# A change to a kernel

A Trainium2 kernel in Tile. Each change is traced through the code before it is run; then its result is given, and at the end why.

## The inputs

From the reference program:

~~~python
D_MODEL = 1024
BATCH = 1
SEQ = 2048
DEPTH = 1
CTX_LEN = 256
GRID_W = 64
MIX_W = D_MODEL
A_W = MIX_W // 2
A_GROUPS = 4
A_GROUP_DIM = A_W // A_GROUPS
A_CHUNK = 128
ROWS_PER_CHUNK = A_CHUNK // GRID_W
B_W = MIX_W - A_W
B_HEADS = 4
B_HEAD_DIM = B_W // B_HEADS
CONV_K = 3
GDN_CHUNK = 64
N_EXPERTS = 16
EC_CAPACITY = 2
EXPERT_FF = 1024
N_MOD = 6
NORM_EPS = 1e-6
COL_QKV = 3 * B_W
N_STATE_COLS = COL_QKV + 4 * B_HEADS
COL_Z_END = N_STATE_COLS + B_W
IN_COLS = COL_Z_END + 2 * A_W
kernel_name = "hybrid_gmlp_gdn_ec_dit_layer"
_drawn_inputs = setup_inputs
def setup_inputs(seed: int = 0) -> dict:
    key = jax.random.key(seed)
    ks = jax.random.split(key, 24)
    f32 = jnp.float32
    nrm = lambda k, shape, s: jax.random.normal(k, shape, f32) * s
    dt = jnp.exp(jax.random.uniform(ks[10], (DEPTH, 2, B_HEADS), f32, np.log(1e-3), np.log(1e-1)))
    return {
        "x": nrm(ks[0], (BATCH, SEQ, D_MODEL), 1.0),
        "c": nrm(ks[1], (BATCH, D_MODEL), 1.0),
        "ctx": nrm(ks[2], (BATCH, CTX_LEN, D_MODEL), 1.0),
        "c_ctx": nrm(ks[3], (D_MODEL,), 1.0),
        "w_mod": nrm(ks[4], (DEPTH, D_MODEL, N_MOD * D_MODEL), 0.5 * D_MODEL ** -0.5),
        "b_mod": nrm(ks[5], (DEPTH, N_MOD * D_MODEL), 0.02),
        "norm1_g": 1.0 + nrm(ks[6], (DEPTH, D_MODEL), 0.05),
        "norm2_g": 1.0 + nrm(ks[7], (DEPTH, D_MODEL), 0.05),
        "w_in": nrm(ks[8], (DEPTH, D_MODEL, IN_COLS), D_MODEL ** -0.5),
        "conv_w": nrm(ks[9], (DEPTH, CONV_K, COL_QKV), CONV_K ** -0.5),
        "a_log": jnp.log(jax.random.uniform(ks[11], (DEPTH, 2, B_HEADS), f32, 1.0, 16.0)),
        "dt_bias": dt + jnp.log(-jnp.expm1(-dt)),
        "gdn_norm_g": 1.0 + nrm(ks[12], (DEPTH, B_HEAD_DIM), 0.05),
        "gm_norm_g": 1.0 + nrm(ks[13], (DEPTH, A_W), 0.05),
        "gm_ws": nrm(ks[14], (DEPTH, A_GROUPS, A_CHUNK, A_CHUNK), A_CHUNK ** -0.5),
        "gm_bs": 1.0 + nrm(ks[15], (DEPTH, A_GROUPS, A_CHUNK), 0.1),
        "w_out": nrm(ks[16], (DEPTH, MIX_W, D_MODEL), MIX_W ** -0.5),
        "w_router": nrm(ks[17], (DEPTH, D_MODEL, N_EXPERTS), D_MODEL ** -0.5),
        "b_router": nrm(ks[18], (DEPTH, N_EXPERTS), 0.01),
        "w_gate": nrm(ks[19], (DEPTH, N_EXPERTS, D_MODEL, EXPERT_FF), D_MODEL ** -0.5),
        "w_up": nrm(ks[20], (DEPTH, N_EXPERTS, D_MODEL, EXPERT_FF), D_MODEL ** -0.5),
        "w_down": nrm(ks[21], (DEPTH, N_EXPERTS, EXPERT_FF, D_MODEL), EXPERT_FF ** -0.5),
        "final_norm_g": 1.0 + nrm(ks[22], (D_MODEL,), 0.05),
    }
def setup_inputs(seed=0):
    import zlib
    import numpy as np
    out = dict(_drawn_inputs(seed))
    spreads = {}
    factors = {'ctx': 8.0,
     'c_ctx': 8.0,
     'b_mod': 2.671,
     'norm1_g': 3.112,
     'norm2_g': 4.986,
     'gdn_norm_g': 7.818,
     'gm_norm_g': 6.926,
     'gm_bs': 3.569,
     'b_router': 8.0}
    for name, (base, spread) in spreads.items():
        noise = np.random.default_rng([zlib.crc32(name.encode()), seed]).standard_normal(out[name].shape)
        drawn = base * np.exp(spread * noise) if base else spread * noise
        out[name] = jnp.asarray(drawn.astype(out[name].dtype))
    for name, factor in factors.items():
        out[name] = (out[name] * factor).astype(out[name].dtype)
    return out
~~~

## The kernel

This version passes the check below. Parts that the changes do not touch are left out, as marked.

~~~python
from contextlib import ExitStack
import concourse.bass as bass
import concourse.tile as tile
from concourse import mybir
from concourse._compat import with_exitstack
F32 = mybir.dt.float32
F32R = mybir.dt.float32r
BF = mybir.dt.bfloat16
I32 = mybir.dt.int32
U16 = mybir.dt.uint16
AF = mybir.ActivationFunctionType
OP = mybir.AluOpType
AX = mybir.AxisListType
PS = bass.MemoryType.PSUM
DR = bass.MemoryType.DRAM
P = 128
D = 1024
# ... lines 18 to 21 left out
NC = 2
NT = NL + NC
NE = 16
# ... lines 25 to 29 left out
def bcast_rows(ap, n, parts=P):
    return bass.AP(tensor=ap.tensor, offset=ap.offset, ap=[[0, parts], [1, n]])
@with_exitstack
def layer_kernel(ctx, tc, x, c, cx, c_ctx, w_mod, b_mod, norm1_g, norm2_g, w_in, conv_w, a_log, dt_bias,
# ... lines 34 to 49 left out
    def etile(shape, dt, name):
        return cst2.tile(shape, dt, name=name)
    def dtile(shape, dt, name):
        return dram.tile(shape, dt, name=name)
    jp = ctile([P, P], F32, "jp")
    nc.gpsimd.iota(jp, pattern=[[1, P]], base=0, channel_multiplier=-1, allow_small_or_imprecise_dtypes=True)
    ident = ctile([P, P], F32, "ident")
    nc.vector.tensor_scalar(ident, jp, 0.0, None, op0=OP.is_equal)
    tri = etile([P, 2, P], F32, "tri")
    nc.vector.tensor_scalar(tri[:, 0, :], jp, 0.0, None, op0=OP.is_ge)
    nc.vector.tensor_scalar(tri[:, 1, :], jp, 0.0, None, op0=OP.is_le)
    negm = etile([P, 2, P], F32, "negm")
# ... lines 62 to 67 left out
    pblk_i = etile([P, 1], I32, "pblk_i")
    nc.vector.tensor_scalar(pblk_i, pid, 5, 1, op0=OP.arith_shift_right, op1=OP.bitwise_and)
    pblk = etile([P, 1], F32, "pblk")
    nc.vector.tensor_copy(pblk, pblk_i)
    cblk = etile([P, 2, 32], F32, "cblk")
    nc.gpsimd.iota(cblk, pattern=[[1, 2], [0, 32]], base=0, channel_multiplier=0,
                   allow_small_or_imprecise_dtypes=True)
    m64 = etile([P, 2, 32], F32, "m64")
    nc.vector.tensor_scalar(m64, cblk, pblk, None, op0=OP.is_equal)
    pe_i = etile([P, 1], I32, "pe_i")
    nc.vector.tensor_scalar(pe_i, pid, 3, None, op0=OP.arith_shift_right)
    pe = etile([P, 1], F32, "pe")
# ... lines 80 to 91 left out
        nc.gpsimd.tensor_scalar(cand[:, :, j], step, float(-(j + 1) if j < 3 else 0), 0.5 if j == 2 else 0.0,
                                op0=OP.mult, op1=OP.add)
    nc.gpsimd.tensor_scalar(cand[:, 0, :], cand[:, 0, :], float(HI0), None, op0=OP.add)
    nc.gpsimd.tensor_scalar(cand[:, 7, :], cand[:, 7, :], float(LO0), None, op0=OP.add)
    cK = ctile([P, 3], BF, "cK")
    nc.vector.memset(cK, 0.0)
    nc.vector.memset(cK[:, 2:3], 224.0)
    siob = ctile([P, 256], BF, "siob")
    nc.gpsimd.iota(siob, pattern=[[1, 256]], base=0, channel_multiplier=0, allow_small_or_imprecise_dtypes=True)
# ... lines 101 to 111 stand in the diff
    kv_d = [dtile([P, 4 if t >= NC else 3, 512], F32, f"kv{t}") for t in range(NT)]
    kk_d = [dtile([P, 2, 512], F32, f"kk{t}") for t in range(NT)]
    gn_d = dtile([2, NT * H, P], F32, "gn")
    rows = etile([P, P], F32, "rows")
    nc.vector.memset(rows, 0.0)
    gm_row = etile([P, 512], F32, "gm_row")
    al_row = etile([P, 8], F32, "al_row")
    dt_row = etile([P, 8], F32, "dt_row")
    br_row = etile([P, NE], F32, "br_row")
    w_rt = etile([P, KT, NE], F32, "w_rt")
    AB = etile([P, NT, 16], F32, "AB")
    cols = etile([P, P], F32, "cols")
    modc = etile([P, 48, 2], F32, "modc")
    G1 = etile([P, 2, KT], F32, "G1")
    GC = etile([P, 2, NT * H], F32, "GC")
    EGC = etile([P, 2, NT * H], F32, "EGC")
    EGK = etile([P, 2, NT * H], F32, "EGK")
    ETO = etile([P, 2, NT * H], F32, "ETO")
    NBET = etile([P, 2, NT * H], F32, "NBET")
    RQ = etile([P, NL, H], F32, "RQ")
    RQ2 = etile([P, NL, H], F32, "RQ2")
    KSS = etile([P, NT, H], F32, "KSS")
    half = ctile([P, 8], F32, "half")
    nc.vector.memset(half, 0.5)
    wsT = etile([P, 4, P], F32, "wsT")
    nhalf = ctile([P, 8], F32, "nhalf")
    nc.vector.memset(nhalf, -0.5)
    def rpow(pool, src, n, mul, add, name, np_=P, out=None):
# ... lines 140 to 144 left out
    def load_w(raw_pool, pool, src, lo_eng=None, stage=None, parts=1, cast=False):
# ... lines 146 to 149 left out
        for s in range(0, 512, 256):
# ... lines 151 to 157 left out
            for k in range(0, KT, KT // parts):
                ks = slice(k, k + KT // parts)
                if not cast:
                    nc.scalar.activation(wh[:, ks, s:s + 256], raw[:, ks], AF.Copy)
                (lo_eng or nc.vector).tensor_tensor(wl[:, ks, s:s + 256], raw[:, ks],
                                                    wh[:, ks, s:s + 256].bitcast(F32), op=OP.subtract)
# ... lines 164 to 172 left out
    with ExitStack() as pa:
        wka = pa.enter_context(tc.tile_pool(name="wka", bufs=2))
        wk = pa.enter_context(tc.tile_pool(name="wkA", bufs=2))
        ps_x = pa.enter_context(tc.tile_pool(name="psxA", bufs=2, space=PS))
        ps_p = pa.enter_context(tc.tile_pool(name="pspA", bufs=3, space=PS))
        ps_t = pa.enter_context(tc.tile_pool(name="pstA", bufs=2, space=PS))
        ps_k = pa.enter_context(tc.tile_pool(name="pskA", bufs=1, space=PS))
# ... lines 180 to 183 left out
        cps = ps_k.tile([P, 512], F32, name="kps")
        nc.tensor.transpose(cps[:, 0:16], crow, ident[0:16, 0:16])
        nc.vector.tensor_copy(cols[:, 0:16], cps[:, 0:16])
        def load_rows():
            nc.sync.dma_start(rows[16:64], b_mod.rearrange("o (k p) -> (o k) p", p=P))
            nc.sync.dma_start(rows[64:72], norm1_g.rearrange("o (k p) -> (o k) p", p=P))
            nc.sync.dma_start(rows[72:80], norm2_g.rearrange("o (k p) -> (o k) p", p=P))
            nc.sync.dma_start(rows[80:84], gm_bs.rearrange("o k p -> (o k) p"))
            nc.sync.dma_start(rows[84:120], conv_w.rearrange("o a (k p) -> (o a k) p", p=P))
            nc.sync.dma_start(rows[120:121], bcast_rows(gdn_norm_g, P, 1))
            rps = ps_k.tile([P, 512], F32, name="kps")
            nc.tensor.transpose(rps[:, :P], rows, ident)
            nc.vector.tensor_copy(cols[:, 16:P], rps[:, 16:P])
        def load_x(src, n):
            xt = wka.tile([P, D], F32, name="aF" if callable(src) else "xt", bufs=1 if callable(src) else 2)
# ... lines 199 to 202 left out
            junk = wka.tile([P, D], BF, name="junk", bufs=1)
            ssq = wk.tile([P, 1], F32, name="ssq")
            nc.scalar.activation(junk[:n], xt[:n], AF.Square, accum_out=ssq[:n])
            r = rpow(wk, ssq, 1, 1.0 / D, EPS, "rx", n)
# ... lines 207 to 209 left out
        nc.vector.tensor_copy(sc2, cols[:, 0:16].rearrange("p (w k) -> p k w", w=2))
        s4 = wk.tile([P, KT, 4], F32R, name="s4m", bufs=1)
        nc.vector.tensor_copy(s4[:, :, 0:2], sc2)
        nc.vector.tensor_tensor(s4[:, :, 2:4], sc2, s4[:, :, 0:2].bitcast(F32), op=OP.subtract)
        sel = wk.tile([4, 2], F32, name="sel", bufs=1)
        nc.vector.tensor_tensor(sel, ident[0:4, 0:2], ident[0:4, 2:4], op=OP.add)
# ... lines 216 to 221 left out
        def hsrc(xt):
            nc.vector.memset(xt[0:16], 0.0)
            nc.sync.dma_start(xt[0:7], bass.AP(tensor=x.tensor, offset=x.offset + 255 * D, ap=[[256 * D, 7], [1, D]]))
            nc.sync.dma_start(xt[7:14], bass.AP(tensor=x.tensor, offset=x.offset + 256 * D, ap=[[256 * D, 7], [1, D]]))
        hfl = wk.tile([P, KT, 14], F32, name="hf", bufs=1)
        def load_halo():
            xh = load_x(hsrc, 14)
            hps = ps_x.tile([P, KT, 14], F32, name="xps")
            for k in range(KT):
                nc.tensor.transpose(hps[:, k, :], xh[0:14, k * P:(k + 1) * P], ident[0:14, 0:14])
            nc.scalar.activation(hfl, hps, AF.Copy)
        ctx_x = None
        nsplit = 0
        for n, i in enumerate((4, 5, 6, 7, 0, 1, 2, 3)):
# ... lines 236 to 241 left out
            mcp = ps_k.tile([P, 512], F32, name="kps")
            if n in DIRECT:
                mps = ps_p.tile([P, 512], F32, name="pj")
                for k in range(KT):
                    nc.tensor.matmul(mps[0:2, 0:256], sc2[:, k, :], st[:, k, :], start=(k == 0), stop=(k == KT - 1))
                mrow = wk.tile([4, 256], F32, name="y", bufs=3)
                nc.scalar.activation(mrow[0:2], mps[0:2, 0:256], AF.Copy)
                for j in range(2):
                    nc.tensor.matmul(mcp[:, 2 * j:2 * j + 2], mrow[0:2, j * P:(j + 1) * P], ident[0:2, 0:2],
                                     start=True, stop=True)
            else:
# ... lines 253 to 256 left out
                nc.scalar.activation(mh[:, :, hf], st, AF.Copy)
                nc.vector.tensor_tensor(ml[:, :, hf], st, mh[:, :, hf].bitcast(F32), op=OP.subtract)
                mps = ps_p.tile([P, 512], F32, name="pj")
                for j, m in enumerate((mh, ml)):
                    for k in range(KT):
                        nc.tensor.matmul(mps[0:4, 0:256], s4[:, k, :], m[:, k, hf], start=(j == 0 and k == 0),
                                         stop=(j == 1 and k == KT - 1))
                mrow = wk.tile([4, 256], F32, name="y", bufs=3)
                nc.scalar.activation(mrow, mps[0:4, 0:256], AF.Copy)
                for j in range(2):
                    nc.tensor.matmul(mcp[:, 2 * j:2 * j + 2], mrow[:, j * P:(j + 1) * P], sel, start=True, stop=True)
            nc.vector.tensor_tensor(modc[:, 2 * i:2 * i + 2, :], mcp[:, 0:4].rearrange("p (j w) -> p j w", w=2),
                                    cols[:, 16 + 2 * i:18 + 2 * i][:, :, None].to_broadcast([P, 2, 2]), op=OP.add)
            if n == HL:
                load_halo()
            if n == 3:
                ctx_x = [load_x(cx[tt * P:(tt + 1) * P, :], P) for tt in range(2)]
        for w in range(2):
            nc.vector.scalar_tensor_tensor(G1[:, w, :], modc[:, 8:16, w], 1.0, cols[:, 64:72],
# ... lines 276 to 283 left out
        nc.vector.tensor_tensor(wab[:, :, 16:32], w_ab, wab[:, :, 0:16].bitcast(F32), op=OP.subtract)
        def make_halo():
            for k in range(KT):
                nc.vector.tensor_scalar(hfl[:, k, :], hfl[:, k, :], G1[:, 0, k:k + 1], modc[:, k, 0:1],
                                        op0=OP.mult, op1=OP.add)
            nc.vector.tensor_copy(halo[0], hfl)
            nc.vector.tensor_tensor(halo[1], hfl, halo[0].bitcast(F32), op=OP.subtract)
        def load_uv(i):
            c0 = NST + 512 * i
            wuv.append(load_w(raw_p, wr if i else wx, w_in[:, c0:c0 + 512], nc.gpsimd if i in UVP else None, parts=UVN[i]))
        def group(g):
            isc = g < 0
            w = 1 if isc else 0
            base = 0 if isc else g * 256
            xs = ctx_x if isc else [load_x(x[base + tt * P:base + (tt + 1) * P, :], P) for tt in range(2)]
            aF = wka.tile([P, KT, 256], F32, name="aF", bufs=1)
            aS = [wk.tile([P, KT, 258], F32R, name=f"aS{s}", bufs=2) for s in range(2)]
            for kk in range(4):
                ps = ps_x.tile([P, 2, 256], F32, name="xps")
                for k2 in range(2):
                    for tt in range(2):
                        k = 2 * kk + k2
                        nc.tensor.transpose(ps[:, k2, tt * P:(tt + 1) * P], xs[tt][:, k * P:(k + 1) * P], ident)
                for k2 in range(2):
                    k = 2 * kk + k2
                    nc.vector.tensor_scalar(aF[:, k, :], ps[:, k2, :], G1[:, w, k:k + 1], modc[:, k, w:w + 1],
                                            op0=OP.mult, op1=OP.add)
                ks = slice(2 * kk, 2 * kk + 2)
                nc.scalar.activation(aS[0][:, ks, 1:257], aF[:, ks, :], AF.Copy)
                nc.vector.tensor_tensor(aS[1][:, ks, 1:257], aF[:, ks, :], aS[0][:, ks, 1:257].bitcast(F32),
                                        op=OP.subtract)
            for s in range(2):
                for side in range(2):
                    dst = aS[s][:, :, 257 * side:257 * side + 1]
                    hi_ = (g - 1) if side == 0 else 7 + g
                    if isc or (g == 0 and side == 0) or (g == 7 and side == 1):
                        nc.vector.memset(dst.bitcast(F32), 0.0)
                        nc.vector.tensor_copy(dst, dst.bitcast(F32))
                    else:
                        nc.vector.tensor_copy(dst, halo[s][:, :, hi_:hi_ + 1].bitcast(F32))
            kl = [None, None]
            ktsl = [None, None]
            t0 = 0 if isc else NC + 2 * g
            for tt in range(2):
                if not isc:
                    for s in range(2):
                        nc.sync.dma_start(a_sp[2 * g + tt][:, s], aS[s][:, :, 1 + tt * P:1 + (tt + 1) * P].bitcast(F32))
            ab = ps_k.tile([P, 512], F32, name="kps")
            for s in range(2):
# ... lines 333 to 357 stand in the diff
                        for h in range(H):
                            hs = slice(h * P, (h + 1) * P)
                            nc.tensor.matmul(kkp[:, hs], ktsl[1][:, tt, hs], ktsl[1 - j][:, tt, hs], start=True, stop=True)
                        kk = wk.tile([P, 512], F32, name="kn", bufs=3)
                        nc.scalar.activation(kk, kkp, AF.Copy)
                        nc.sync.dma_start(kk_d[t0 + tt][:, j, :], kk)
                    ct = kind * 4 + c4
                    cs = slice(c4 * P, (c4 + 1) * P)
                    pj = ps_p.tile([P, 512], F32, name="pj")
# ... lines 367 to 369 left out
                    nc.scalar.activation(y, pj[:, 1:257], AF.Copy, scale=cols[:, 96 + ct:97 + ct])
                    nc.vector.scalar_tensor_tensor(y, pj[:, 0:256], cols[:, 84 + ct:85 + ct], y,
                                                   op0=OP.mult, op1=OP.add)
                    nc.vector.scalar_tensor_tensor(y, pj[:, 2:258], cols[:, 108 + ct:109 + ct], y,
                                                   op0=OP.mult, op1=OP.add)
                    sy = (kts[:, :, cs] if kind < 2 else
                          wk.tile([P, 256], F32, name="sy", bufs=3).rearrange("p (t i) -> p t i", t=2))
                    nc.scalar.activation(sy, y.rearrange("p (t i) -> p t i", t=2), AF.Silu)
                    for tt in range(2):
                        nc.tensor.transpose(tok[tt][:, cs], sy[:, tt, :], ident)
                for tt in range(2):
                    t = t0 + tt
                    if kind == 2:
                        vt = wk.tile([P, H, P], F32, name="kn", bufs=3)
                        nc.vector.tensor_tensor(vt, tok[tt].rearrange("p (h d) -> p h d", h=H),
                                                kl[tt][:, :, None].to_broadcast([P, H, P]), op=OP.mult)
# ... lines 386 to 388 left out
                    nc.scalar.activation(sq, tok[tt], AF.Square)
                    s4 = wk.tile([P, 4], F32, name="s4")
                    nc.vector.tensor_reduce(s4, sq.rearrange("p (h d) -> p h d", h=H), axis=AX.X, op=OP.add)
                    nc.sync.dma_start(kv_d[t][:, 3 - kind, :], kts[:, tt, :])
                    if kind == 0:
# ... lines 394 to 396 left out
                    kl[tt] = wk.tile([P, H], F32, name="kl", bufs=4)
                    nc.gpsimd.tensor_tensor(kl[tt], KSS[:, t, :], half[:, 0:H], op=OP.pow)
                    kn = wk.tile([P, 512], F32, name="kn", bufs=3)
                    nc.scalar.activation(kn, tok[tt], AF.Copy)
                    nc.sync.dma_start(kv_d[t][:, 0, :], kn)
                if g == 7 and kind < 2:
                    load_uv(kind)
        bgw = {}
        def late_mod(g, at, c0):
            hl = [None, None]
            def split(i):
                j0 = 16 + 4 * g + 2 * i
                raw = raw_p.tile([P, KT, 256], F32, name="raw")
                nc.sync.dma_start(raw, w_mod[:, j0 * P:(j0 + 2) * P].rearrange("(k p) f -> p k f", p=P))
                acc = wk.tile([P, 256], F32, name="acc")
                nc.vector.tensor_scalar(acc, raw[:, 0, :], cols[:, 0:1], None, op0=OP.mult)
                for k in range(1, KT):
                    nc.vector.scalar_tensor_tensor(acc, raw[:, k, :], cols[:, k:k + 1], acc, op0=OP.mult, op1=OP.add)
                hl[i] = wk.tile([P, 512], F32R, name=("sq", "kn")[i], bufs=(1, 3)[i]).rearrange("p (n f) -> p n f", n=2)
                nc.scalar.activation(hl[i][:, 0], acc, AF.Copy)
                nc.vector.tensor_tensor(hl[i][:, 1], acc, hl[i][:, 0].bitcast(F32), op=OP.subtract)
# ... lines 418 to 440 stand in the diff
            wps = ps_k.tile([P, 512], F32, name="kps")
            for g in range(4):
                nc.tensor.transpose(wps[:, g * P:(g + 1) * P], wsn[:, g, :], ident)
            nc.scalar.activation(wsT, wps.rearrange("p (g t) -> p g t", g=4), AF.Copy)
        for m in range(8):
            late_mod(m, LMG[m // 2], LMC[m % 2])
        bgw.setdefault(MDG, {}).setdefault(2, []).append(store_mod)
        for g in range(-1, 8):
            if g == HG:
# ... lines 450 to 454 left out
    dg_d = [[dtile([96, 1024], F32, f"dg{d}_{b}") for b in range(3)] for d in range(2)]
    of_d = [dtile([P, H, 96], F32, f"of{t}") for t in range(NT)]
    ub_d = [[dtile([96, 1024], F32, f"ub{d}_{b}") for b in range(3)] for d in range(2)]
    fin_d = [[dtile([48 * 32, 64], F32, f"fin{d}_{b}") for b in range(3)] for d in range(2)]
    POS = {t: (b, i) for b, ts in enumerate(BATCH) for i, t in enumerate(ts)}
    sc_d = [dtile([P, 2, 512], F32, f"sc{t}") for t in range(NT)]
    ya_d = [dtile([P, 2, 4, P], F32, f"ya{t}") for t in range(NL)]
    zg_d = [dtile([P, 512], F32, f"zg{t}") for t in range(NL)]
    o_d = [dtile([P, 512], F32, f"o{t}") for t in range(NL)]
    def split_store(pool, ps, name, scale=1.0):
        hl = pool.tile([P, 2, 4, P], F32R, name=name)
        nc.scalar.activation(hl[:, 0], ps, AF.Copy, scale=scale)
        nc.vector.scalar_tensor_tensor(hl[:, 1], ps, scale, hl[:, 0].bitcast(F32), op0=OP.mult, op1=OP.subtract)
        return hl
    with ExitStack() as pb:
        wkb = pb.enter_context(tc.tile_pool(name="wkb", bufs=1))
        wk = pb.enter_context(tc.tile_pool(name="wkB", bufs=1))
# ... lines 472 to 477 left out
        nc.vector.tensor_scalar(cols[:, 120:121], cols[:, 120:121], 0.5, None, op0=OP.mult)
# ... lines 479 to 481 left out
        nc.sync.dma_start(br_row, bcast_rows(b_router, NE))
# ... lines 483 to 487 left out
        for d in range(2):
            nc.vector.tensor_tensor(xa[:, d], AB[:, :, 4 * d:4 * d + 4],
# ... lines 490 to 512 left out
        for d in range(2):
            nc.scalar.activation(eb[:, d], AB[:, :, 8 + 4 * d:12 + 4 * d], AF.Exp, scale=-1.0)
# ... lines 515 to 519 left out
        def gates():
# ... lines 521 to 528 left out
            nc.vector.tensor_tensor(EG2, gps[:, 2 * nh:4 * nh], GC2, op=OP.subtract)
# ... lines 530 to 533 left out
            for d in range(2):
                tp = ps_q.tile([P, 512], F32, name="kk")
                nc.tensor.transpose(tp[0:nh, 0:P], GC[:, d, :], ident)
# ... lines 537 to 540 left out
            sw = wk.tile([P, P], F32, name="sq", bufs=1).rearrange("p (e k) -> p e k", e=NE)
            nc.vector.tensor_tensor(sw, w_rt.rearrange("p k e -> p e k"), modc[:, None, 24:32, 0].to_broadcast([P, NE, KT]),
                                    op=OP.mult)
            sr = wk.tile([P, NE], F32, name="sr", bufs=1)
            nc.vector.tensor_reduce(sr, sw, axis=AX.X, op=OP.add)
            sps = ps_q.tile([P, 512], F32, name="kk")
            nc.tensor.matmul(sps[:, 0:NE], ones, sr, start=True, stop=True)
            nc.vector.tensor_tensor(br_row, sps[:, 0:NE], br_row, op=OP.add)
# ... lines 549 to 590 left out
        def mix_b(st, t):
# ... lines 592 to 595 left out
            hl = split_store(wk, pt, "yas")
            nc.sync.dma_start(ya_d[t], hl.bitcast(F32))
        def prep(t, mm):
# ... lines 599 to 625 left out
            for d in range(2):
# ... lines 627 to 629 left out
                for p in range(2):
                    rs, cs = slice(64 * p + 32 * ra, 64 * p + 32 * ra + 32), slice(64 * p + 32 * cb, 64 * p + 32 * cb + 32)
                    o0 = 64 * ra + 32 * p
# ... lines 633 to 674 left out
        def finish(s, lv, ud):
# ... lines 676 to 713 left out
            for d in range(2):
                for p in range(2):
                    r0, c0 = 64 * p + 32 * d, 64 * p + 32 * (1 - d)
                    nc.scalar.activation(UF[d][r0:r0 + 32, :, c0:c0 + 32], p2[64 * d + 32 * p:64 * d + 32 * p + 32], AF.Copy)
            yield
            p3 = lv()[:, 0:256].rearrange("p (h c) -> p h c", h=H)
            for d in range(2):
                a_ = A_[d]
                for h in range(H):
                    if d == 0:
                        nc.tensor.transpose(p3[a_, h, :], UF[d][a_, h, a_], ident[a_, a_])
                    else:
                        nc.tensor.matmul(p3[a_, h, :], UF[d][a_, h, a_], ident[a_, a_], start=True, stop=True)
            nc.scalar.activation(F, p3, AF.Copy)
# ... lines 728 to 731 left out
            nc.scalar.activation(V6, p4, AF.Copy)
# ... lines 733 to 738 left out
            for d in range(2):
                a_, b_ = A_[d], A_[1 - d]
                nc.scalar.activation(UF[d][a_, :, b_], p5[a_], AF.Copy)
            return UF
        def drive(gens):
            res = [None] * len(gens)
            live = list(enumerate(gens))
            while live:
                nxt = []
                for i, g in live:
                    try:
                        next(g)
                        nxt.append((i, g))
# ... lines 752 to 800 left out
    gt2r = late.tile([P, D], F32, name="gt2r")
    AFF = late.tile([P, 2, NE, 8], F32, name="AFF")
    with ExitStack() as pc:
        wkv = pc.enter_context(tc.tile_pool(name="wkv", bufs=1))
        wks = pc.enter_context(tc.tile_pool(name="wks", bufs=1))
        wk = pc.enter_context(tc.tile_pool(name="wkC", bufs=1))
        ow = pc.enter_context(tc.tile_pool(name="owC", bufs=1))
        ps_s = pc.enter_context(tc.tile_pool(name="pssC", bufs=3, space=PS))
        ps_m = pc.enter_context(tc.tile_pool(name="psmC", bufs=1, space=PS))
        ps_t = pc.enter_context(tc.tile_pool(name="pstC", bufs=2, space=PS))
        ps_l = pc.enter_context(tc.tile_pool(name="pslC", bufs=2, space=PS))
        S = [None, None]
        def make_rows():
            wrs = ow.tile([P, KT, 32], F32R, name="wrs", bufs=1)
            wrm = ow.tile([P, KT, NE], F32, name="wrm", bufs=1)
            nc.vector.tensor_tensor(wrm, w_rt, modc[:, 32:40, 0:1].to_broadcast([P, KT, NE]), op=OP.mult)
            nc.vector.tensor_copy(wrs[:, :, 0:NE], wrm)
# ... lines 818 to 824 stand in the diff
            for i in range(2):
                wh = wr.tile([P, KT, 512], F32R, name="wh")
                wl = wr.tile([P, KT, 512], F32R, name="wl")
                for j in range(4):
                    js = slice(j * P, (j + 1) * P)
                    cs = slice(i * 512 + j * P, i * 512 + (j + 1) * P)
                    raw = ow.tile([P, D], F32, name="ft", bufs=2).rearrange("p (k f) -> p k f", k=KT)
                    nc.sync.dma_start(raw, w_out[:, cs].rearrange("(k p) f -> p k f", p=P))
                    nc.vector.tensor_tensor(raw, raw, gt1r[:, None, cs].to_broadcast([P, KT, P]), op=OP.mult)
                    nc.scalar.activation(wh[:, :, js], raw, AF.Copy)
                    nc.vector.tensor_tensor(wl[:, :, js], raw, wh[:, :, js].bitcast(F32), op=OP.subtract)
                wo.append((wh, wl))
            return wo
        def scan(t, d, first, store, UF):
# ... lines 839 to 847 left out
            else:
# ... lines 849 to 852 left out
                for h in range(H):
                    nc.vector.scalar_tensor_tensor(vr[:, h, :], ks[:, h, :], EGC[:, d, ci + h:ci + h + 1],
                                                   vr[:, h, :], op0=OP.mult, op1=OP.subtract)
# ... lines 856 to 860 left out
            if VNE:
                for h in range(H):
                    nc.scalar.activation(vn[:, h, :], vps[:, h, :], AF.Copy, scale=NBET[:, d, ci + h:ci + h + 1])
# ... lines 864 to 877 left out
            if lat:
# ... lines 879 to 889 left out
                nc.scalar.activation(ot, av, AF.Copy)
# ... lines 891 to 897 left out
        def out_norm(t, o):
            o1 = ow.tile([P, 512], F32, name="oo", bufs=1)
            nc.sync.dma_start(o1, o_d[t])
            o = o.rearrange("p h i -> p (h i)")
            zg = ow.tile([P, 512], F32, name="zl", bufs=1)
            nc.sync.dma_start(zg, zg_d[t])
            ya = ow.tile([P, 2, 4, P], F32R, name="yal", bufs=2)
            nc.gpsimd.dma_start(ya, ya_d[t])
            xt = ow.tile([P, D], F32, name="xo", bufs=3)
# ... lines 907 to 910 left out
            s4 = ow.tile([P, 4], F32, name="s4", bufs=2)
            nc.vector.tensor_reduce(s4, sq.rearrange("p (h d) -> p h d", h=4), axis=AX.X, op=OP.add)
            nc.vector.tensor_tensor(s4, s4, RQ2[:, t, :], op=OP.mult)
            r = rpow(ow, s4, 4, 1.0 / P, EPS, "ro")
# ... lines 915 to 920 left out
            for h in range(H):
                nc.tensor.transpose(pt[:, h, :], o[:, h * P:(h + 1) * P], ident)
            yb = split_store(ow, pt, "yb", cols[:, 120:121])
# ... lines 924 to 940 left out
        def route_half(i, xt, hT, lp):
            pt = ps_t.tile([P, 4, P], F32, name="tp")
            for k in range(4):
                kk = 4 * i + k
                nc.tensor.transpose(pt[:, k, :], xt[:, kk * P:(kk + 1) * P], ident)
            ks = slice(4 * i, 4 * i + 4)
            nc.scalar.activation(hT[:, 0, ks, :], pt, AF.Copy)
            nc.vector.tensor_tensor(hT[:, 1, ks, :], pt, hT[:, 0, ks, :].bitcast(F32), op=OP.subtract)
            for j in range(2):
                for k in range(4 * i, 4 * i + 4):
# ... lines 951 to 961 stand in the diff
            nc.vector.tensor_reduce(mx[:, 0:1], lg, axis=AX.X, op=OP.max)
            nc.vector.tensor_scalar(mx[:, 0:1], mx[:, 0:1], -1.0, None, op0=OP.mult)
            nc.scalar.activation(lg, lg, AF.Exp, bias=mx[:, 0:1], accum_out=mx[:, 1:2])
            nc.vector.reciprocal(mx[:, 1:2], mx[:, 1:2])
            nc.vector.tensor_scalar(AFF[:, t % 2, :, t // 2], lg, mx[:, 1:2], None, op0=OP.mult)
        drain = [0]
        def out_proj(t, ya, yb, xt):
            ft = ow.tile([P, D], F32, name="ft", bufs=2)
            if drain[0] < 2:
# ... lines 971 to 973 left out
                ssq = ow.tile([P, 1], F32, name="ssq", bufs=2)
                nc.scalar.activation(ft, xt, AF.Square, accum_out=ssq)
                r = rpow(ow, ssq, 1, 1.0 / D, EPS, "rh")
                f_row(t, xt, r, ft, False)
                return t, xt, r
            hT = ow.tile([P, 2, KT, P], F32R, name="hT", bufs=1)
            lp = lv_c().rearrange("p (h i) -> p h i", h=4)
            ssq = ow.tile([P, 2], F32, name="ssq2", bufs=1)
            for i in range(2):
# ... lines 983 to 989 left out
                route_half(i, xt, hT, lp)
            nc.sync.dma_start(h_rows[t * P:(t + 1) * P, :], xt)
            nc.vector.tensor_tensor(ssq[:, 0:1], ssq[:, 0:1], ssq[:, 1:2], op=OP.add)
            r = rpow(ow, ssq[:, 0:1], 1, 1.0 / D, EPS, "rh")
            out_aff(t, lp, r)
            f_row(t, xt, r, ft, True)
        def out_route(t, xt, r):
            hT = ow.tile([P, 2, KT, P], F32R, name="hT", bufs=1)
            lp = lv_c().rearrange("p (h i) -> p h i", h=4) if drain[0] else ps_t.tile([P, 4, P], F32, name="tp")
            for i in range(2):
                route_half(i, xt, hT, lp)
            out_aff(t, lp, r)
# ... lines 1002 to 1018 left out
        for s in range(NT):
            late_o = s >= NC + NL // 2
            gens = [scan(t, d, s == 0, not late_o, UF[d]) for d, t in enumerate(tiles(s))]
            if 1 <= s < NT - 1:
                gens.append(finish(s + 1, lv_c, ud_c))
            res = drive(gens)
            if len(gens) > 2:
                UN = res[2]
            drain[0] = int(s == NT - 1)
            if late_o:
                for d, t in enumerate(tiles(s)):
                    pend.append((t - NC, res[d]))
# ... lines 1031 to 1037 stand in the diff
        while pend or any(f is not None for f in fly):
            drain[0] += 1
            advance(pend.pop(0) if pend else None)
    early.close()
    moe(tc, ctx, locals())
def moe(tc, ctx, env):
    nc = tc.nc
    (cst, ctile, AFF, topc, ident, ones, pid, wr, raw_p, load_w, mm3, rpow, gt2r, h_rows, f_rows, out, w_gate, w_up, w_down,
     final_norm_g) = (env[n] for n in (
         "cst", "ctile", "AFF", "topc", "ident", "ones", "pid", "wr", "raw_p", "load_w", "mm3", "rpow", "gt2r", "h_rows",
         "f_rows", "out", "w_gate", "w_up", "w_down", "final_norm_g"))
    with ExitStack() as pd:
# ... lines 1050 to 1056 left out
        ps_t = pd.enter_context(tc.tile_pool(name="pstD", bufs=2, space=PS))
        ps_c = pd.enter_context(tc.tile_pool(name="pscD", bufs=1, space=PS))
        tk = ExitStack()
        wk = tk.enter_context(tc.tile_pool(name="wkT", bufs=1))
        vp = ps_c.tile([P, 2, P], F32, name="c")
        for s in range(2):
            nc.tensor.transpose(vp[:, s, :], AFF[:, s].rearrange("p e g -> p (e g)"), ident)
# ... lines 1064 to 1068 left out
        nc.scalar.activation(V, vp.rearrange("p s n -> p (s n)"), AF.Copy)
# ... lines 1070 to 1074 left out
        for i in range(15):
# ... lines 1076 to 1100 left out
            if i == 6:
                npre = wk.tile([P, 1], F32, name="npre", bufs=1)
                nc.vector.tensor_tensor(npre, cd[:, 3:4], inc, op=OP.subtract)
# ... lines 1104 to 1112 left out
            elif i < 14:
                cd = wk.tile([P, 4], F32, name="cd", bufs=15)
                nc.vector.tensor_tensor(cd, tcd, inc.to_broadcast([P, 4]), op=OP.subtract)
# ... lines 1116 to 1142 left out
        SL = rt.tile([P, 2, NE, 8], F32, name="SL", bufs=1)
# ... lines 1144 to 1162 left out
        wk = pd.enter_context(tc.tile_pool(name="wkD", bufs=1))
# ... lines 1164 to 1207 left out
        def expert(e, st, mid=None):
# ... lines 1209 to 1211 left out
            for i in range(2):
                gw = next_w(w_gate[0, e, :, i * 512:(i + 1) * 512])
                uw = next_w(w_up[0, e, :, i * 512:(i + 1) * 512])
                for f in range(4):
# ... lines 1216 to 1224 left out
                    nc.scalar.activation(hS[0][:, ff, :], sg_, AF.Copy)
                    nc.vector.tensor_tensor(hS[1][:, ff, :], sg_, hS[0][:, ff, :].bitcast(F32), op=OP.subtract)
                if mid is not None and i == 0:
                    nx = mid()
            ye = wk.tile([P, 2, D], F32, name="ye", bufs=1)
            if e >= NE - NLAST:
                hr = wk.tile([P, 2, D], F32, name="hr", bufs=1)
                for hf in range(2):
                    off = bass.IndirectOffsetOnAxis(ap=idx[:, hf:hf + 1], axis=0)
# ... lines 1234 to 1244 left out
            if e == NE - 1:
                dws = [next_w(d) for d in dsrc]
                for hf in range(2):
                    ssq = wk.tile([P, 2], F32, name="sse", bufs=2)
                    yn = wk.tile([P, D], F32, name="ht", bufs=2)
                    for i in range(2):
# ... lines 1251 to 1253 left out
                        jk = wk.tile([P, D], BF, name="jk", bufs=1)
# ... lines 1255 to 1258 left out
                    r = rpow(wk, ssq[:, 0:1], 1, 1.0 / D, EPS, "rf")
                    nc.scalar.activation(yn[:, 0:512], yn[:, 0:512], AF.Copy, scale=r)
                    nc.vector.scalar_tensor_tensor(yn[:, 512:D], hr[:, hf, 512:D], r, fng[:, 512:D],
                                                   op0=OP.mult, op1=OP.mult)
                    nc.gpsimd.indirect_dma_start(out=out, out_offset=bass.IndirectOffsetOnAxis(ap=idx[:, hf:hf + 1], axis=0),
# ... lines 1264 to 1269 left out
            if e < NE - NLAST:
                for hf in range(2):
                    nc.gpsimd.indirect_dma_start(out=h_rows,
                                                 out_offset=bass.IndirectOffsetOnAxis(ap=idx[:, hf:hf + 1], axis=0),
                                                 in_=ye[:, hf, :], in_offset=None, compute_op=OP.add)
                return nx
            for hf in range(2):
                off = bass.IndirectOffsetOnAxis(ap=idx[:, hf:hf + 1], axis=0)
# ... lines 1278 to 1280 left out
                yn = wk.tile([P, D], F32, name="ht", bufs=2)
# ... lines 1282 to 1284 left out
        fng = wk.tile([P, D], F32, name="fng", bufs=1)
        nc.sync.dma_start(fng, bass.AP(tensor=final_norm_g.tensor, offset=final_norm_g.offset, ap=[[0, P], [1, D]]))
        def final_norm(src, dst):
            jk = wk.tile([P, D], BF, name="jk", bufs=1)
            ssq = wk.tile([P, 1], F32, name="ssq", bufs=2)
            nc.scalar.activation(jk, src, AF.Square, accum_out=ssq)
            r = rpow(wk, ssq, 1, 1.0 / D, EPS, "rf")
            nc.vector.scalar_tensor_tensor(dst, src, r, fng, op0=OP.mult, op1=OP.mult)
        def final_tile(t):
            ht = wk.tile([P, D], F32, name="ht", bufs=2)
# ... lines 1295 to 1299 left out
        with tc.issue_after(last[1].ins):
            pre.append(load_w(raw_p, wx, w_gate[0, 0, :, 512:1024], nc.gpsimd, parts=PQ, cast=C2))
        guard = tc.issue_after(last[0].ins)
        for e in range(NE):
            nx = mid = None
            if e + 1 < NE:
# ... lines 1306 to 1312 left out
            for t in FTS.get(e, ()):
# ... lines 1314 to 1322 left out
VI = 0
MIDE = range(15)
PA = 0
PB = 1.8
VNE = False
EB = 2
UVP = ()
UVN = (4, 4, 4)
MB = {mybir.EngineType.PE}
# ... lines 1332 to 1338 stand in the diff
LMC = (0, 4)
FS = (36, 43)
MA = 4
MBB = 6
DGB = 1
GLB = (2, 3, 2)
HG = 0
HL = 1
RN = 0
# ... lines 1348 to 1361 left out
TCARGS = dict(schedule_with_timeline_sim=True)
# ... lines 1363 to 1366 left out
def kernel(**inputs):
# ... lines 1368 to 1374 left out
    for name in _INS:
        a = _np.ascontiguousarray(inputs[name])
        arrays[f"in_{name}_dram"] = a
        args.append(nc.dram_tensor(f"in_{name}_dram", a.shape, _mybir.dt.from_np(a.dtype), kind="ExternalInput").ap())
    for i, (shape, dtype) in enumerate(_OUTS):
        dt = _mybir.dt.from_np(_np.dtype(dtype))
        args.append(nc.dram_tensor(f"out_{i}_dram", shape, dt, kind="ExternalOutput").ap())
# ... lines 1382 to 1386 left out
~~~

## The check

Each version is built for the chip and then run in the instruction-level simulator with its race detector on. The run must end, and the outputs must be finite and agree with the reference within bounds. A version can fail by a data race, a semaphore race, a deadlock, NaN or inf, wrong values, a read of memory that it has not written, or a refusal by the build. The simulator fills memory that was never written with NaN and refuses most reads of bytes that still belong to an earlier tile. Tile gives a tile its slot at its first write; tiles of one tag take their slots in the order in which the code first writes them, while other ready work may be reordered; a deadlock over slots is found when the kernel is built.

## Change 1, to the kernel above

~~~diff
--- before.py
+++ after.py
@@ -101,11 +101,10 @@
     topc = (blkb, belb, cand, step, cK, siob)
     sel2 = etile([32, 16], F32, "sel2")
     nc.vector.tensor_tensor(sel2, ident[0:32, 0:16], ident[0:32, 16:32], op=OP.add)
-    sel2r = etile([32, 16], F32R, "sel2r")
-    nc.vector.tensor_copy(sel2r, sel2)
     onesr = etile([P, 2], F32R, "onesr")
     nc.vector.tensor_copy(onesr, ones[:, 0:2])
-    mod_d = dtile([4, D], F32, "mod_d")
+    mod_d = dtile([8, 512], F32, "mod_d")
+    modf_d = dtile([4, D], F32, "modf_d")
     h_rows = dtile([T, D], F32, "h_rows")
     f_rows = dtile([T, D], F32, "f_rows")
     a_sp = [dtile([P, 2, KT, P], F32, f"a_sp{t}") for t in range(NL)]
@@ -333,25 +332,18 @@
                 for k in range(KT):
                     nc.tensor.matmul(ab[0:32, 0:256], wab[:, k, :], aS[s][:, k, 1:257],
                                      start=(s == 0 and k == 0), stop=(s == 1 and k == KT - 1))
-            abs_ = wk.tile([32, 512], F32R, name="kn", bufs=3).rearrange("p (n f) -> p n f", n=2)
-            nc.scalar.activation(abs_[:, 0], ab[0:32, 0:256], AF.Copy)
-            nc.vector.tensor_tensor(abs_[:, 1], ab[0:32, 0:256], abs_[:, 0].bitcast(F32), op=OP.subtract)
-            def ab_sel():
-                for tt in range(2):
-                    for j in range(2):
-                        nc.tensor.matmul(ab[:, 256 + 16 * tt:272 + 16 * tt], abs_[:, j, tt * P:(tt + 1) * P], sel2r,
-                                         start=(j == 0), stop=(j == 1))
-                nc.vector.tensor_copy(AB[:, t0:t0 + 2, :], ab[:, 256:288].rearrange("p (t e) -> p t e", t=2))
-            work = dict(bgw.get(g, {}))
-            work.setdefault(ABC, []).append(ab_sel)
+            abs_ = wk.tile([32, 256], F32, name="abs_", bufs=1)
+            nc.scalar.activation(abs_, ab[0:32, 0:256], AF.Copy)
+            for tt in range(2):
+                nc.tensor.matmul(ab[:, 256 + 16 * tt:272 + 16 * tt], abs_[:, tt * P:(tt + 1) * P], sel2,
+                                 start=True, stop=True)
+            nc.vector.tensor_copy(AB[:, t0:t0 + 2, :], ab[:, 256:288].rearrange("p (t e) -> p t e", t=2))
             for kind in range(1 if isc else 0, 3):
                 wh, wl = wq[kind]
                 tok = [ps_t.tile([P, 512], F32, name="tok") for tt in range(2)]
                 if kind < 2:
                     kts = ktsl[kind] = wk.tile([P, 2, 512], F32, name=f"kts{kind}", bufs=1)
                 for c4 in range(4):
-                    for fn in work.get(4 * (kind - 1 if isc else kind) + c4, ()):
-                        fn()
                     if kind == 2 and not (isc and c4 % 2):
                         tt, j = divmod(c4, 2)
                         kkp = ps_k.tile([P, 512], F32, name="kps")
@@ -418,23 +410,27 @@
             def fin():
                 mcp = ps_k.tile([P, 512], F32, name="kps")
                 for i in range(2):
-                    for j in range(2):
-                        o0 = 4 * i + 2 * j
-                        for n in range(2):
-                            nc.tensor.matmul(mcp[:, o0:o0 + 2], hl[i][:, n, j * P:(j + 1) * P], onesr,
-                                             start=(n == 0), stop=(n == 1))
-                j0 = 16 + 4 * g
-                nc.vector.tensor_tensor(modc[:, j0:j0 + 4, 0], mcp[:, 0:8:2], cols[:, 16 + j0:20 + j0], op=OP.add)
+                    for n in range(2):
+                        nc.tensor.matmul(mcp[0:2, i * 256:(i + 1) * 256], onesr, hl[i][:, n], start=(n == 0), stop=(n == 1))
+                mr = wk.tile([P, 512], F32, name="kn", bufs=3)
+                nc.scalar.activation(mr[0:1], mcp[0:1], AF.Copy)
+                nc.sync.dma_start(mod_d[g:g + 1], mr[0:1])
             for c, fn in ((c0, lambda: split(0)), (c0 + LMS, lambda: split(1)), (c0 + LMF, fin)):
                 bgw.setdefault(at, {}).setdefault(c, []).append(fn)
         def store_mod():
+            mt = wk.tile([P, 256], F32, name="y", bufs=3)[:, 0:P]
+            nc.sync.dma_start(mt[32:64], mod_d.rearrange("m (k p) -> (m k) p", p=P))
+            nc.vector.tensor_tensor(mt[32:64], mt[32:64], rows[32:64], op=OP.add)
+            mps = ps_k.tile([P, 512], F32, name="kps")
+            nc.tensor.transpose(mps[:, 0:32], mt[32:64], ident[32:64, 32:64])
+            nc.scalar.activation(modc[:, 16:48, 0], mps[:, 0:32], AF.Copy)
             nc.vector.scalar_tensor_tensor(modc[:, 32:40, 0], modc[:, 32:40, 0], 1.0, cols[:, 72:80],
                                            op0=OP.add, op1=OP.mult)
             mps = ps_k.tile([P, 512], F32, name="kps")
             nc.tensor.transpose(mps[0:32, 0:P], modc[:, 16:48, 0], ident)
             mr = wk.tile([32, 256], F32, name="y", bufs=3)[:, 0:P]
             nc.scalar.activation(mr, mps[0:32, 0:P], AF.Copy)
-            nc.sync.dma_start(mod_d.rearrange("m (k p) -> (m k) p", p=P), mr)
+            nc.sync.dma_start(modf_d.rearrange("m (k p) -> (m k) p", p=P), mr)
         def make_ws():
             wsn = wk.tile([P, 4, P], F32, name="kn", bufs=3)
             nc.sync.dma_start(wsn, gm_ws[0].rearrange("g t s -> t g s"))
@@ -818,7 +814,7 @@
             nc.vector.tensor_tensor(wrs[:, :, NE:32], wrm, wrs[:, :, 0:NE].bitcast(F32), op=OP.subtract)
             gt1r = ow.tile([P, D], F32, name="xo", bufs=3)
             for i, dst in enumerate((gt1r, bcr[:, 1], bcr[:, 0], gt2r)):
-                nc.sync.dma_start(dst, bass.AP(tensor=mod_d.tensor, offset=mod_d.offset + i * D, ap=[[0, P], [1, D]]))
+                nc.sync.dma_start(dst, bass.AP(tensor=modf_d.tensor, offset=modf_d.offset + i * D, ap=[[0, P], [1, D]]))
             return wrs, gt1r
         def load_wo(gt1r):
             wo = []
@@ -951,11 +947,9 @@
                     nc.tensor.matmul(lp[0:32, 0, :], wrs[:, k, :], hT[:, j, k, :], start=(j == 0 and k == 0),
                                      stop=(j == 1 and k == KT - 1))
         def out_aff(t, lp, r):
-            lt = ow.tile([32, 2, P], F32R, name="lt", bufs=1)
-            nc.scalar.activation(lt[:, 0], lp[0:32, 0, :], AF.Copy)
-            nc.vector.tensor_tensor(lt[:, 1], lp[0:32, 0, :], lt[:, 0].bitcast(F32), op=OP.subtract)
-            for j in range(2):
-                nc.tensor.matmul(lp[:, 1, 0:NE], lt[:, j], sel2r, start=(j == 0), stop=(j == 1))
+            lt = ow.tile([32, P], F32, name="lt", bufs=1)
+            nc.scalar.activation(lt, lp[0:32, 0, :], AF.Copy)
+            nc.tensor.matmul(lp[:, 1, 0:NE], lt, sel2, start=True, stop=True)
             lg = ow.tile([P, NE], F32, name="lg", bufs=2)
             nc.vector.scalar_tensor_tensor(lg, lp[:, 1, 0:NE], r, br_row, op0=OP.mult, op1=OP.add)
             mx = ow.tile([P, 2], F32, name="mxe", bufs=2)
@@ -1031,7 +1025,7 @@
                     if len(pend) > LAG:
                         advance(pend.pop(0))
             UF = UN
-            if s == 2:
+            if s == MRS:
                 bcr = ow.tile([P, 2, D], F32, name="bcr", bufs=1)
                 wrs, gt1r = make_rows()
                 wo = load_wo(gt1r)
@@ -1332,7 +1326,7 @@
 PACE = True
 GS = (6, 7, 10)
 MDG = 6
-ABC = 1
+MRS = 2
 LMS = 1
 LMF = 3
 LMG = (1, 2, 3, 4)
~~~

### Trace

**Step 1. The hunks in order.**
- Hunk 101: `sel2r` goes from the constants. `mod_d` becomes `[8, 512]`, and a new DRAM tile `modf_d` is `[4, D]`.
- Hunk 333: `abs_` becomes an F32 `[32, 256]` tile under its own tag. The two selecting matmuls use `sel2` and run at once, into `ab[:, 256:288]`. `ab_sel`, `work = dict(bgw.get(g, {}))` and the loop `for fn in work.get(...)` are removed.
- Hunk 418: `fin` puts `onesr` as stationary, writes `mcp[0:2, 0:512]`, copies row 0 to `mr` (tag `kn`) and stores it to `mod_d[g:g + 1]`. `store_mod` reloads `mod_d`, adds `rows[32:64]`, transposes, fills `modc[:, 16:48, 0]`, and stores to `modf_d`.
- Hunk 818: `make_rows` reads `modf_d`.
- Hunk 951: `lt` becomes F32 `[32, P]`, with one matmul by `sel2`.
- Hunks 1031 and 1332: `s == MRS`, with `MRS = 2` in place of `ABC`.

**Step 2. Constants.** Does any reader of `sel2r` remain? The printed readers were `ab_sel` and `out_aff`, and both are rewritten. `sel2` is F32 `[32, 16]`, written by the `tensor_tensor` before it. `MRS = 2` equals the old literal, so the call at `s == 2` keeps its place. `ABC` has no printed reader left.

**Step 3. The `ab` selection.** `ab` is one bank, 512 F32 columns. The accumulation into `ab[0:32, 0:256]` ends at `s == 1, k == KT - 1`. The activation then reads it into `abs_`. For tt = 0, lhsT is `abs_[:, 0:128]`, 32 by 128, and rhs is `sel2`, 32 by 16, so the output is 128 by 16 at columns 256:272. For tt = 1 the output is at 272:288. `start=True` clears the written-bits of the bank, but the Trainium skill's PSUM page says that data stays, and no accumulation is pending there. The matmul reads `abs_`, so it also comes after the activation's read of the bank. `AB[:, t0:t0 + 2, :]` gets 32 elements per partition, as its shape asks. Both operands are F32, so no dtype mixing arises. This part holds.

**Step 4. The `kps` slot.** `ps_k` has one buffer. The `ab` tile used to live until `ab_sel`; now its last reader is the copy into `AB`, before any later `kps` tile in the kind loop. The single slot is released sooner, which cannot create a cycle. The new `abs_` tag takes 1024 bytes per partition, a small growth.

**Step 5. `fin` taken alone.** lhsT `onesr` is `[P, 2]` and rhs `hl[i][:, n]` is `[P, 256]`, both F32R, giving 2 by 256. For i = 0 the columns are 0:256, n = 0 starts and n = 1 stops; for i = 1 they are 256:512. The two groups are not open together. `mr[0:1]` is 1 by 512 and matches `mod_d[g:g + 1]`. The inner `g` is the parameter of `late_mod`, m from 0 to 7, so eight rows would be covered. The ones sum over partitions is the right reduction of `acc`.

**Step 6. `store_mod` taken alone.** `mod_d` viewed as `(m k) p` is 32 by 128. Row 4m + q is modulation chunk 16 + 4m + q. `rows[16:64]` holds `b_mod` chunks 0 to 47, so `rows[32:64]` is chunks 16 to 47, matching. `mt[32:64]` and `rows[32:64]` start in the same quadrant. The transpose gives `mps[:, 0:32]`, copied to `modc[:, 16:48, 0]`. The second transpose and the store to `modf_d`, viewed as 32 by 128, fit in size.

**Step 7. Who calls these functions?** `late_mod` only registers: `bgw.setdefault(at, {}).setdefault(c, []).append(fn)`. For m = 0, `at` is `LMG[0]` = 1 and c is `LMC[0]` = 0, then 1 and 3. For a middle value, m = 3, `at` is `LMG[1]` = 2 with c = 4, 5 and 7. For m = 7, `at` is `LMG[3]` = 4, with c = 4, 5 and 7. `store_mod` is likewise appended under group `MDG` = 6, position 2. In the old code `group(1)` took `bgw.get(1)` into `work` and called each entry in the c4 loop. In the new `group`, the loop body goes from `for c4 in range(4):` straight to `if kind == 2 and ...`. Neither `bgw` nor `work` is read there.

Could a left-out line call them? Lines 367 to 369, 386 to 388, 394 to 396 and 450 to 454 are not printed, and the diff leaves them alone. A caller there would have run the same lists a second time beside the old `work` loop. Among the printed lines, every use of `bgw` is a registration.

**Step 8. What is then never written.** The early loop writes `modc[:, 2 * i:2 * i + 2, :]` for i = 0 to 7, so columns 0:16 only. Columns 16:48 had `fin` as their writer before and `store_mod` now, and neither runs. `mod_d` has no writer. `modf_d` has its only writer inside `store_mod`, so it has none either.

Readers remain:
- `gates` computes `sw` from `modc[:, None, 24:32, 0]`; `sr`, `sps` and `br_row` follow.
- `make_rows` multiplies `w_rt` by `modc[:, 32:40, 0:1]`.
- `make_rows` loads `gt1r`, `bcr` and `gt2r` from `modf_d`, 4 rows broadcast over 128 partitions.

The last is a read of a whole tile without any write. `modc` is written in its columns 0:16, but its columns 24:32 hold the NaN fill.

**Step 9. `out_aff`.** `lt` is 32 by 128, `sel2` is 32 by 16, and the output `lp[:, 1, 0:NE]` is 128 by 16. The activation has read `lp[0:32, 0, :]` before the matmul clears bits. Exact halves are no longer split, yet F32 operands need no split. Nothing wrong here.

**Step 10. Weighing.** The rewritten arithmetic of steps 3, 5, 6 and 9 is consistent. The deciding fault is the removed dispatch: no printed line runs `split`, `fin` or `store_mod`. This does not depend on a schedule. `modf_d` would be read without ever having been written, and `modc[:, 24:32, 0]` likewise. If the tools let both reads through, the NaN fill would travel through `br_row` and `gt1r` to the outputs, so E stands second. The expected first report is a read of never-written memory, because `modf_d` has no writer at all. The rewritten bodies look like real work, not a stub.

Verdict before the run: it reads memory that it has not written, or goes out of bounds (chance of passing: 4 in 100).

### Result

The version read memory that it had not written, or went out of bounds.

~~~text
RuntimeError: Attempt to read data for sbuf tensor modc_195 (id: 34) accessed memory that's uninitialized
~~~

## Trying a fix

Steps 7 and 8 found this: modc_195 is the tile modc, whose columns 16:48 lost their writer with the dispatch loop. Step 10 expected modf_d in the first report. The repair calls the lists in bgw again; the loop in group is the only place matching their positions.

~~~diff
--- before.py
+++ after.py
@@ -345,4 +345,6 @@
                     kts = ktsl[kind] = wk.tile([P, 2, 512], F32, name=f"kts{kind}", bufs=1)
                 for c4 in range(4):
+                    for fn in bgw.get(g, {}).get(4 * (kind - 1 if isc else kind) + c4, ()):
+                        fn()
                     if kind == 2 and not (isc and c4 % 2):
                         tt, j = divmod(c4, 2)
~~~

Groups 1 to 4 then fill the eight rows of mod_d, and group 6 runs store_mod, which writes modc[:, 16:48, 0] and modf_d before their readers. The bodies of fin and store_mod run for the first time, and the tag acc returns beside the new abs_, 1024 bytes per partition, so SBUF may overflow. No other kn tile comes between split(1) and fin, so a slot deadlock looks unlikely. Chance of passing: 83 in 100.

The patched version passed the check.

The run confirms that calling the lists again is enough: the patch cures the fault, and `fin`, `store_mod` and `modf_d` now work together. It does not show the SBUF room left, nor anything on a chip, where the patched version was not run. The early `ab` selection and the two-stage store stay, so only the removal of the dispatch is given up. No other printed place needs mending.

## Why change 1 failed

The check's own rule decides: a version can fail by a read of memory that it has not written. Before the change the loop over `work` called the functions listed in `bgw`, in groups 1 to 4 and 6, ahead of `gates` and `make_rows`.

On a chip (not run) the code would use whatever SBUF and DRAM held in place of the late modulation columns. The router bias, `gt1r` and `gt2r` would be wrong.

The trace in hindsight. Steps 7 and 8 decided it, and they hold.

Step 10 is wrong on the first report: "because `modf_d` has no writer at all". The message names `modc`. Step 8 had already listed `gates`, which stands in the earlier phase, ahead of `make_rows`. The unwritten `modf_d` is the same fault further on, and the patched version writes it through the restored call of `store_mod`.

Step 7's doubt about a caller in left-out lines is settled by the failing run. The rewritten arithmetic in steps 3, 5, 6 and 9 also stands in the patched version, which passed.

To carry over. When a change removes a loop that calls deferred functions, list each function still registered and each part of a tile that only they write, then find the readers. The report names the first such read that runs; program order only suggests which one that is, since ready work may be reordered.
